# A change to a kernel

A Trainium2 kernel in Tile. Each change is traced through the code before it is run; then its result is given, and at the end why.

## The inputs

From the reference program:

~~~python
D_MODEL = 1024
BATCH = 1
SEQ = 128
DEPTH = 1
DEC_BATCH = 1
DEC_SEQ = 1024
PAST_LEN = 128
GRID_W = 64
GLA_HEADS = 4
GLA_DK = D_MODEL // 16
GLA_DV = D_MODEL // 8
GLA_LOWRANK = 16
GLA_GATE_NORM = 16.0
HGRN_HEADS = 4
HGRN_EXPAND = D_MODEL // 8
HGRN_DV = D_MODEL // 8
GLA_KW = GLA_HEADS * GLA_DK
GLA_VW = GLA_HEADS * GLA_DV
HGRN_KW = HGRN_HEADS * HGRN_EXPAND
HGRN_VW = HGRN_HEADS * HGRN_DV
IN_SIZES = (GLA_KW, GLA_KW, GLA_VW, GLA_VW, 2 * GLA_LOWRANK, HGRN_KW, 2 * HGRN_KW, HGRN_VW, HGRN_VW)
IN_WIDTH = GLA_KW * 2 + GLA_VW * 2 + 2 * GLA_LOWRANK + HGRN_KW * 3 + HGRN_VW * 2
FFN_HIDDEN = ((8 * D_MODEL // 3 + 127) // 128) * 128
CONV_W = 3
CHUNK = 16
EPS = 1e-6
kernel_name = 'hybrid_gla_hgrn2_diffusion_step'
_drawn_inputs = setup_inputs
def setup_inputs(seed: int = 0) -> dict:
    key = jax.random.key(seed)
    ks = jax.random.split(key, 24)
    n = lambda i, shape: jax.random.normal(ks[i], shape, jnp.float32)
    return {
        'x_prompt': n(0, (BATCH, SEQ, D_MODEL)),
        'x_sample': n(1, (DEC_BATCH, DEC_SEQ, D_MODEL)),
        'state_gla': 0.5 * n(2, (DEC_BATCH, DEPTH, 2, GLA_HEADS, GLA_DK, GLA_DV)),
        'state_hgrn': 0.5 * n(3, (DEC_BATCH, DEPTH, 2, HGRN_HEADS, HGRN_EXPAND, HGRN_DV)),
        'c': n(4, (DEC_BATCH, D_MODEL)),
        'c_ctx': n(5, (D_MODEL,)),
        'w_ada': 0.5 * D_MODEL ** -0.5 * n(6, (DEPTH, D_MODEL, 6 * D_MODEL)),
        'b_ada': 0.02 * n(7, (DEPTH, 6 * D_MODEL)),
        'norm1': 1.0 + 0.02 * n(8, (DEPTH, D_MODEL)),
        'norm2': 1.0 + 0.02 * n(9, (DEPTH, D_MODEL)),
        'w_in': D_MODEL ** -0.5 * n(10, (DEPTH, D_MODEL, IN_WIDTH)),
        'w_gla_up': GLA_LOWRANK ** -0.5 * n(11, (DEPTH, 2, GLA_LOWRANK, GLA_KW)),
        'b_gla': 0.1 * n(12, (DEPTH, 2, GLA_KW)),
        'hgrn_lb': 0.5 * n(13, (DEPTH + 1, 2, HGRN_KW)),
        'gla_norm': 1.0 + 0.02 * n(14, (DEPTH, GLA_DV)),
        'hgrn_norm': 1.0 + 0.02 * n(15, (DEPTH, HGRN_DV)),
        'w_out': D_MODEL ** -0.5 * n(16, (DEPTH, D_MODEL, D_MODEL)),
        'w_ffn_up': D_MODEL ** -0.5 * n(17, (DEPTH, D_MODEL, 2 * FFN_HIDDEN)),
        'ffn_conv': (CONV_W * CONV_W) ** -0.5 * n(18, (DEPTH, CONV_W, CONV_W, 2 * FFN_HIDDEN)),
        'b_ffn_conv': 0.02 * n(19, (DEPTH, 2 * FFN_HIDDEN)),
        'w_ffn_down': FFN_HIDDEN ** -0.5 * n(20, (DEPTH, FFN_HIDDEN, D_MODEL)),
        'final_norm': 1.0 + 0.02 * n(21, (D_MODEL,)),
    }
def setup_inputs(seed=0):
    import zlib
    import numpy as np
    out = dict(_drawn_inputs(seed))
    spreads = {}
    factors = {'state_gla': 8.0,
     'state_hgrn': 7.513,
     'norm2': 8.0,
     'gla_norm': 8.0,
     'hgrn_norm': 8.0,
     'b_ffn_conv': 8.0,
     'final_norm': 2.749}
    for name, (base, spread) in spreads.items():
        noise = np.random.default_rng([zlib.crc32(name.encode()), seed]).standard_normal(out[name].shape)
        drawn = base * np.exp(spread * noise) if base else spread * noise
        out[name] = __import__('jax').numpy.asarray(drawn.astype(out[name].dtype))
    for name, factor in factors.items():
        out[name] = (out[name] * factor).astype(out[name].dtype)
    return out
~~~

## The kernel

This version passes the check below. Parts that the changes do not touch are left out, as marked.

~~~python
from contextlib import ExitStack, nullcontext
from itertools import chain
import concourse.bass as bass
import concourse.tile as tile
from concourse import mybir
from concourse._compat import with_exitstack
F32 = mybir.dt.float32
F32R = mybir.dt.float32r
BF16 = mybir.dt.bfloat16
U8 = mybir.dt.uint8
AF = mybir.ActivationFunctionType
ALU = mybir.AluOpType
PSUM = bass.MemoryType.PSUM
DRAM = bass.MemoryType.DRAM
P = 128
D = 1024
NS = 1024
NT = 1152
NTILE = 9
KT = 8
BL = 384
NHID = 22
NPAIR = 11
# ... lines 24 to 29 stand in the diff
EPS = 1e-6
def aps(t, off, dims, p0=0, p1=P):
    b = t[p0:p1, off : off + 1]
    return bass.AP(b.tensor, b.offset, [list(b.ap[0])] + [list(d) for d in dims])
def flat(t):
    n = len(t.shape)
    if n == 2:
        return t
    names = " ".join("abcdef"[: n - 1])
    return t.rearrange(f"p {names} -> p ({names})")
@with_exitstack
def kernel_body(ctx: ExitStack, tc: tile.TileContext, ins, outs, stop=None):
    nc = tc.nc
    y_prompt, y_sample, new_gla, new_hgrn = outs
    def pool(stack, name, bufs, space=None, side=None):
        kw = {} if space is None else {"space": space}
        if side is not None:
            kw["side"] = side
        return stack.enter_context(tc.tile_pool(name=name, bufs=bufs, reuse_waits="tile", **kw))
    mm = nc.tensor.matmul
    anchor = {}
    def after(key):
        return tc.issue_after(anchor[key].ins) if key in anchor else nullcontext()
# ... lines 53 to 61 left out
    low_masks = mixc.tile([P, NLOW, LB], U8, name="low_masks")
# ... lines 63 to 67 left out
    scr_merged = [[dram.tile([P, 2, 2, BL], F32, name=f"scr_m{p}_{b}") for b in range(3)] for p in range(4)]
# ... lines 69 to 79 left out
    slots = {"w": [wpa], "raw": [rawp], "n": 0, "fixed": None, "raws": [], "hold": False, "held": []}
# ... lines 81 to 83 left out
    def next_raw():
        slots["raws"].append(slots["raws"].pop(0))
        return slots["raws"][-1]
    def load_w(srcs, shape, eng):
        if slots["fixed"]:
            raw = next_raw()
            hi, lo = slots["fixed"].pop(0)
            slots["fixed"].append((hi, lo))
        else:
            wp = turn("w")
            raw = turn("raw").tile([P] + shape, F32, name="raw", tag="raw")
            hi = wp["h"].tile([P] + shape, F32R, name="wh", tag="wh")
            lo = wp["l"].tile([P] + shape, F32R, name="wl", tag="wl")
        if isinstance(srcs, (list, tuple)):
            n = shape[-1] // len(srcs)
            for i, src in enumerate(srcs):
                anchor["load"] = nc.sync.dma_start(raw[..., i * n : (i + 1) * n], src)
        else:
            anchor["load"] = nc.sync.dma_start(raw, srcs)
        def split():
            nc.scalar.activation(hi, raw, AF.Copy)
            split_lo(eng, lo, raw, hi)
        if slots["hold"]:
            slots["held"].append(split)
# ... lines 108 to 141 left out
    def seq_cols(c):
        seq.append((1, lambda: w_cols(w_in, c, nc.gpsimd)))
    def seq_wide(c):
        seq.append((2, lambda: w_wide(w_in, [c], nc.gpsimd)))
    stored = set()
    def seq_w_out(*fs):
        for f in fs:
            stored.add(len(seq))
            seq.append((1, lambda f=f: split_w_out(f)))
# ... lines 151 to 177 left out
    seq.append((1, held_cols))
    n_in = len(seq)
    for f in (0, 1, 2, 7):
        seq.append((1, lambda f=f: reload_w_out(f)))
    seq.append((1, lambda: reload_w_out(0)))
# ... lines 183 to 198 left out
    def seq_product(p):
        for j in range(NPAIR):
            seq.append((1, lambda j=j: load_pair(p, j)))
    for p in (1, 2, 6):
        seq_product(p)
    seq.append((0, lambda: split_prompt()))
    for f in range(NHID):
        seq.append((1, lambda f=f: w_rows(w_down, f, nc.vector)))
# ... lines 207 to 209 left out
    def prefetch_w(limit=99):
        slots = 0
        k = pos["used"]
        while k < pos["end"] and slots + seq[k][0] <= min(limit, pos["slots"]):
            slots += seq[k][0]
            if k >= pos["issued"]:
                pos["got"].append(seq[k][1]())
# ... lines 217 to 222 left out
            prefetch_w()
        pos["used"] += 1
        return pos["got"][pos["used"] - 1]
    def next_ws(n):
        prefetch_w()
        pos["used"] += n
        return pos["got"][pos["used"] - n : pos["used"]]
    es_ps1 = ExitStack()
    ps_mm = pool(es_ps1, "ps_mm", 2, PSUM)
    ps_lv = pool(es_ps1, "ps_lv", 2, PSUM)
    ps_x = pool(es_ps1, "ps_x", 1, PSUM)
    ps_o = pool(es_ps1, "ps_o", 2, PSUM)
    ps_a = pool(es_ps1, "ps_a", 1, PSUM)
# ... lines 236 to 242 stand in the diff
    xp = pool(es0, "x", 3)
    tp = pool(es0, "t", 7)
    crow = rowp.tile([16, P], F32, name="crow")
    nc.sync.dma_start(crow[0:8, :], ins["c_ctx"].rearrange("(k p) -> k p", p=P))
    nc.sync.dma_start(crow[8:16, :], ins["c"].rearrange("o (k p) -> (o k) p", p=P))
    nc.sync.dma_start(ident, ins["ident"])
    modr = {}
    def load_bias(gi, g):
        nc.vector.memset(modr[g], 0.0)
        t = modr[g][:, :]
        pitch = list(t.ap[0])[0]
        for v in range(2):
            dst = bass.AP(t.tensor, t.offset + v * pitch, [[32 * pitch, 4], [1, 512]])
# ... lines 256 to 264 left out
    def ada_mm(ps, piece, kt, js):
        for i, j in enumerate(js):
            mm(
                ps[32 * j : 32 * j + 32, :],
# ... lines 269 to 275 left out
    def ada_finish(g, ps):
        nc.vector.tensor_tensor(modr[g], ps, modr[g], op=ALU.add)
# ... lines 278 to 304 left out
    def rstd_of(sq_pool, x, tag, junk=None):
        if junk is None:
# ... lines 307 to 310 left out
        anchor["pow"] = nc.gpsimd.tensor_tensor(st[:, 1:2], st[:, 0:1], mhalf[:, 0:1], op=ALU.pow)
# ... lines 312 to 326 left out
    for i in range(2):
        ps = (ps_a, ps_mm)[i].tile([2 * 32, 512], F32, name="ada", tag=("ada", "mm")[i])
        psA.append(ps)
        for kt in range(KT):
# ... lines 331 to 334 left out
            for j in range(2):
                mm(
                    ps[32 * j : 32 * j + 32, :],
# ... lines 338 to 390 left out
    def modulate(g, xns, s, b, hi, lo, psum, tpool, lo_eng, each=None, t_act=(), kts=range(KT)):
        for kt in kts:
# ... lines 393 to 397 left out
            parts = [(0, BL, 1)] if g < 2 else [(0, 2 * P, 1), (2 * P, BL, 0)]
            for c0, c1, v in parts:
                if kt in t_act:
                    nc.scalar.activation(
                        t[:, c0:c1], pt[:, c0:c1], AF.Identity, scale=s(kt, v), bias=b(kt, v)
                    )
                    continue
# ... lines 405 to 408 left out
            for (c0, c1, hp_), (_, _, lp_) in zip(h_, l_):
                nc.scalar.activation(hp_, t[:, c0:c1], AF.Copy)
                split_lo(lo_eng[kt % len(lo_eng)], lp_, t[:, c0:c1], hp_)
            if each is not None:
                each(kt, t)
    h1h = [[hp.tile([P, BL], F32R, name=f"h1h{k}", tag="h") for _ in range(3)] for k in range(KT)]
    h1l = [[hp.tile([P, BL], F32R, name=f"h1l{k}", tag="h") for _ in range(3)] for k in range(KT)]
    def proj_d(w, b):
        hi, lo = w
        ps = ps_mm.tile([P, BL], F32, name="mm", tag="mm")
        n = 0
        for kt in range(KT):
            for a, h in ((hi, h1h), (hi, h1l), (lo, h1h)):
                mm(ps, a[:, kt, :], h[kt][b], start=(n == 0), stop=(n == 23))
                n += 1
        return ps
    def new_pj(nm):
        return pjp.tile([P, BL], F32, name=nm, tag="pj")
    def evac(ps, nm, scale=1.0):
        t = new_pj(nm)
        nc.scalar.activation(t, ps, AF.Copy, scale=scale)
        return t
    first_q, first_k = {}, {}
    for g in (2, 1, 0):
# ... lines 433 to 436 left out
        plr = ps_mm.tile([P, BL], F32, name="mm", tag="mm")
        parts_lr = []
        def lr_part(kt, t):
            parts_lr.append((kt, t))
# ... lines 441 to 443 left out
            while parts_lr:
                kt, t = parts_lr.pop()
                j = kt % 4
                with tc.issue_after(last.ins) if last is not None else nullcontext():
                    last = mm(
# ... lines 449 to 455 left out
        for i in range(2):
            if g == 2 and i == 1:
                ada_first(1)
            modulate(
# ... lines 460 to 465 left out
                ((ps_o, "o"), (ps_lv, "lv")),
# ... lines 467 to 473 left out
        nc.scalar.activation(lrs, plr, AF.Copy)
# ... lines 475 to 483 left out
            first_k[1] = evac(proj_d(wk, 1), "kj")
            first_q[0] = evac(proj_d(wq, 0), "qj", 0.125)
            first_k[0] = evac(proj_d(wk, 0), "kj")
    mraw = wap_.tile([P, 7, P], F32, name="mraw", tag="wa")
    nc.sync.dma_start(mraw, ins["masks"])
    nc.vector.tensor_copy(masks, mraw)
    for j in range(0, P, LB):
        nc.vector.tensor_copy(low_masks[j : j + LB], mraw[j : j + LB, 0:NLOW, j : j + LB])
    es0.close()
    s2 = const.tile([P, KT, 2], F32, name="s2")
    b2 = const.tile([P, KT, 2], F32, name="b2")
    gate1, conv_c, last_head, w_late, again = {}, [], [], {}, {}
    vp = pool(es1, "v", 4)
# ... lines 497 to 506 stand in the diff
    ORDER = (2, 1, 0)
    T_ORDER = (6, 7, 8, 3, 4, 5, 0, 1, 2)
    def proj_d_steps(w, b, done):
        hi, lo = w
        ps = ps_mm.tile([P, BL], F32, name="mm", tag="mm")
        n = 0
        for kt in range(KT):
            for a, h in ((hi, h1h), (hi, h1l), (lo, h1h)):
                anchor["fill"] = mm(ps, a[:, kt, :], h[kt][b], start=(n == 0), stop=(n == 23))
                n += 1
            if kt == KT - 1:
                done(ps)
            yield 3 * BL
    def proj_t_steps(w, t, done):
        ps = ps_mm.tile([P, 2 * P], F32, name="mm", tag="mm")
        ts_ = slice(t % 3 * P, (t % 3 + 1) * P)
        n = 0
        for kt in range(KT):
            hi, lo = w[kt // 4]
            for h, a in ((h1h, hi), (h1h, lo), (h1l, hi)):
                anchor["fill"] = mm(
                    ps, h[kt][t // 3][:, ts_], a[:, kt % 4, :], start=(n == 0), stop=(n == 23)
                )
                n += 1
            if kt == KT - 1:
                done(ps)
            yield 3 * 2 * P
    def cols_steps(into, nm, scale=1.0):
        w = next_w()
        for b in ORDER:
            def done(ps, b=b):
                into[b] = evac(ps, nm, scale)
            yield from proj_d_steps(w, b, done)
    def v_steps(into):
        w = next_w()
        vs = [vp.tile([P, NTILE, P], F32, name="v", tag="v") for _ in range(2)]
        into.extend(vs)
        for t in T_ORDER:
            def done(ps, t=t):
                for i in range(2):
                    nc.scalar.activation(vs[i][:, t, :], ps[:, i * P : (i + 1) * P], AF.Copy)
            yield from proj_t_steps(w, t, done)
    def g_steps(into, norm_col):
        w = next_w()
        for b in range(3):
            def done(ps, b=b):
                g = new_pj("g")
                with after("exp"):
                    anchor["sigmoid"] = nc.scalar.activation(g, ps, AF.Sigmoid)
                nc.vector.scalar_tensor_tensor(
                    g, ps, vcol[:, norm_col : norm_col + 1], g, op0=ALU.mult, op1=ALU.mult
                )
                into[b] = g
            yield from proj_d_steps(w, b, done)
    D_COLS, V_COLS = 9 * KT * BL, 3 * NTILE * KT * 2 * P
# ... lines 562 to 564 left out
    for n in range(6):
        u = Group()
        u.gla = n < 2
        u.hd = n - 2
        u.tau = n
        u.heads = [(0, 64), (64, P)] if u.gla else [(0, P)]
        u.q, u.k, u.f, u.bb = {}, {}, {}, {}
        u.v, u.g = [], [{} for _ in u.heads]
        u.tot, u.res, u.stf, u.stb = {}, {}, {}, {}
        groups.append(u)
# ... lines 575 to 578 left out
    def fill_steps():
        early = []
        for f in range(2):
            early.append(qp.tile([P, 2, BL], F32R, name="me", tag="Q"))
# ... lines 583 to 586 left out
        conv_c.append(late.tile([P, 396], F32, name="convc"))
# ... lines 588 to 613 left out
        with tc.issue_after(held.ins):
            ws[2] = next_w()
        nc.sync.dma_start(wos[4].bitcast(F32), scr_wo[4])
        ms.append(load_merged(0, 3))
        ws.update({f: (t[:, 0, :], t[:, 1, :]) for f, t in wos.items()})
# ... lines 619 to 628 left out
        for b in range(2):
            if b == 1:
                ms = [load_merged(b, p) for p in range(4)]
            for i in range(3):
                t = 3 * b + i
                xs = flat(vp.tile([P, NTILE, P], F32, name="v", tag="v"))
# ... lines 635 to 637 left out
                for half, f in FIRST if t == 0 else [(half, f) for half in range(2) for f in range(7)]:
                    cs = slice(half * 512, (half + 1) * 512)
                    if f == 0:
                        pss[half] = ps_mm.tile([P, 512], F32, name="mm", tag="mm")
                    ps = pss[half]
                    for n, (a, wi) in enumerate(((0, 0), (0, 1), (1, 0))):
                        lhs = early[f][:, a, ts_] if b == 0 and f < 2 else ms[f // 2][:, f % 2, a, ts_]
                        anchor["fill"] = mm(ps, lhs, ws[f][wi][:, cs], start=(f + n == 0), stop=(f == 6 and n == 2))
                    if f == 6:
                        e = evp.tile([P, 512], F32, name="ev", tag="ev")
                        nc.vector.tensor_tensor(e, ps, gate[:, cs], op=ALU.mult)
                        nc.vector.tensor_tensor(e, e, xs[:, cs], op=ALU.add)
                        nc.gpsimd.dma_start(scr_pre[t][:, cs], e)
                    yield 3 * 512
                if t == 0:
                    cv = ins["ffn_conv"].rearrange("o a b (k p) -> (o a b k) p", p=P)
                    cr = flat(vp.tile([P, NTILE, P], F32, name="v", tag="v"))
# ... lines 655 to 662 left out
                if t == 4:
                    pos["end"] = n_in + 4
                    w_late.update({f: ws[f] for f in range(1, 7)})
# ... lines 666 to 668 left out
    parts = [(v_steps, (groups[0].v,), V_COLS)]
    pairs = {}
    def part_cols(into, nm, scale=1.0):
        parts.append((cols_steps, (into, nm, scale), D_COLS))
    def part_v(into):
        parts.append((v_steps, (into,), V_COLS))
    def part_g(n):
        u = groups[n]
        for i in range(len(u.heads)):
            parts.append((g_steps, (u.g[i], col["gla_norm" if u.gla else "hgrn_norm"]), D_COLS))
# ... lines 679 to 691 left out
    parts.append((fill_steps, (), FILL_COLS))
    def all_steps():
        for fn, args, _ in parts:
            yield from fn(*args)
    GOALS = [0] + [c * D_COLS for c in (5.5, 11.5, 18.1, 23.7, 28.6)] + [30 * D_COLS + FILL_COLS - REST_COLS]
    wupp = pool(es1, "wup", 1)
    def start_group(u):
        if u.gla:
# ... lines 700 to 708 left out
        for d, st, c in ((0, u.stf, 0), (1, u.stb, 7)):
            st[c] = stp.tile([P, P], F32, name="st", tag="st")
            nc.sync.dma_start(st[c], src[d])
    def gates(u, b):
        fb = fbp.tile([P, 2, BL], F32, name="fb", tag="fb")
        k = kp.tile([P, 2, BL], F32, name="k", tag="k")
        if u.gla:
# ... lines 716 to 718 left out
            for d in range(2):
                ps = ps_o.tile([P, BL], F32, name="o", tag="o")
                mm(ps, u.wup[:, d, :], lrs, start=True, stop=True)
                bc = vcol[:, col["b_gla"] + 2 * d + u.tau : col["b_gla"] + 2 * d + u.tau + 1]
                first = nc.scalar.activation(k[:, d, :], ps, AF.Abs, bias=bc)
                pss.append(ps)
                bcs.append(bc)
            with tc.issue_after(first.ins), after("sigmoid"):
                ld = nc.scalar.preload_act_table_set("natural_log_exp_and_others")
            with tc.issue_after(ld.ins):
                for d in range(2):
                    a = k[:, d, :]
                    f = fb[:, 1 - d, :]
                    nc.scalar.activation(a, a, AF.Exp, scale=-1.0)
# ... lines 733 to 735 left out
                    anchor["exp"] = nc.scalar.activation(f, f, AF.Exp, scale=1.0 / 16.0)
            nc.scalar.activation(k[:, 0, :], u.k[b], AF.Copy)
            nc.vector.tensor_copy(k[:, 1, :], u.k[b])
            return fb, k, u.k[b]
        for i, src in ((1, u.f[b]), (0, u.bb[b])):
# ... lines 741 to 743 left out
            with after("exp"):
                nc.scalar.activation(fb[:, i, :], src, AF.Sigmoid)
                nc.scalar.activation(k[:, dd, :], src, AF.Sigmoid, scale=-1.0)
            nc.vector.tensor_scalar(fb[:, i, :], fb[:, i, :], oc, lc, op0=ALU.mult, op1=ALU.add)
            nc.vector.tensor_scalar(k[:, dd, :], k[:, dd, :], oc, None, op0=ALU.mult)
        k0 = flat(sp.tile([P, 3, P], F32, name="k0", tag="S"))
        nc.gpsimd.tensor_tensor(k0, k[:, 0, :], k[:, 1, :], op=ALU.add)
        return fb, k, k0
    def levels(u, b, fb, k, k0):
        q = u.q[b]
        Q = qp.tile([P, 2, BL], F32, name="Q", tag="Q")
        Qf_, kf_, ff_ = flat(Q), flat(k), flat(fb)
        nc.vector.tensor_tensor(Q, fb, q.unsqueeze(1).to_broadcast([P, 2, BL]), op=ALU.mult)
        S = [sp.tile([P, 3, P], F32, name="S", tag="S") for _ in u.heads]
        SL = [S_[:, :, 0:LB] for S_ in S]
        u.res[b] = (S, Q)
        def halves(lev):
# ... lines 761 to 767 stand in the diff
            return t
        def update(lev):
            h, NB = halves(lev)
            mix = [[BL + h, 2], [2 * h, NB], [1, h]]
            qm = aps(Qf_, 0, mix)
            nc.vector.tensor_tensor(qm, qm, aps(ff_, 2 * h - 1, [[BL - h, 2], [2 * h, NB], [0, h]]), op=ALU.mult)
            km = aps(kf_, 0, mix)
            nc.vector.tensor_tensor(
                km, km, aps(ff_, BL + 2 * h - 1, [[-(BL + h), 2], [2 * h, NB], [0, h]]), op=ALU.mult
            )
            t2 = aps(ff_, 2 * h - 1, [[BL, 2], [2 * h, NB]])
            nc.vector.tensor_tensor(t2, t2, aps(ff_, h - 1, [[BL, 2], [2 * h, NB]]), op=ALU.mult)
        def queries(lev, src, i, j, r0, r1):
            c = i * P + j * LB
            if lev < NLOW:
                h = 1 << max(lev, 0)
                if src is not Q:
                    return src[r0:r1, c : c + LB]
                return aps(Qf_, c, [[2 * h, LB // (2 * h)], [BL + h, 2], [1, h]], r0, r1)
            w = LB << (lev - NLOW)
            o = 1 - j * LB // w % 2
            c = i * P + j * LB // (2 * w) * 2 * w + o * w
            return (src[r0:r1, o] if src is Q else src[r0:r1])[:, c : c + w]
        def burst(*parts):
            widths = [LB << max(lev - NLOW, 0) for lev, _, _ in parts]
            pss = [ps_lv.tile([P, 3 * sum(widths)], F32, name="lv", tag="lv") for _ in u.heads]
            strips, at = [], 0
            for w in widths:
                strips.append([ps[:, at : at + 3 * w].rearrange("p (i n) -> p i n", i=3) for ps in pss])
                at += 3 * w
            last = anchor.get("paced")
            with tc.high_priority(offset=BURST_AHEAD):
                for (lev, keys, src), got in zip(parts[::-1], strips[::-1]):
                    for i in range(3):
                        for j in range(P // LB):
                            js = slice(j * LB, (j + 1) * LB)
                            for ps, (r0, r1) in zip(got, u.heads):
                                with tc.issue_after(last.ins) if last is not None else nullcontext():
                                    last = mm(
                                        ps[js, i, :],
                                        keys[r0:r1, i * P + j * LB : i * P + (j + 1) * LB],
                                        queries(lev, src, i, j, r0, r1),
                                        start=True,
                                        stop=True,
                                        skip_group_check=True,
                                    )
            return strips, last
        def keep(lev, strip):
            for S_, SL_, ps in zip(S, SL, strip):
                if lev < NLOW:
                    nc.vector.copy_predicated(SL_, low_masks[:, lev : lev + 1, :].to_broadcast([P, 3, LB]), ps)
                    continue
                w = LB << (lev - NLOW)
                n = P // w
                nc.vector.copy_predicated(
                    S_.rearrange("p i (j n) -> p i j n", j=n),
# ... lines 824 to 854 stand in the diff
        for i in (2, 1, 0):
            c = 3 * b + i
            need = [d for d in range(2) if not (d == 0 and c == 7) and not (d == 1 and c == 0)]
            yield "keys", 0
            pku = ps_x.tile([P, 4, P], F32, name="x", tag="x")
            pk, pu = pku[:, 0:2, :], pku[:, 2:4, :]
            for d in need:
                nc.tensor.transpose(pk[:, d, :], k[:, d, i * P : (i + 1) * P], ident)
            kts = ktp.tile([P, 2, P], F32, name="kt", tag="kt")
            d0, d1 = need[0], need[-1] + 1
            nc.scalar.activation(kts[:, d0:d1, :], pk[:, d0:d1, :], AF.Copy)
            yield "product", 0
            for d in need:
                for v, (r0, r1) in zip(u.v, u.heads):
                    anchor["mm"] = mm(pu[r0:r1, d, :], kts[:, d, r0:r1], v[:, c, :], start=True, stop=True, skip_group_check=True)
            if c == 8:
                for d in range(2):
                    o = stp.tile([P, P], F32, name="st", tag="st")
                    nc.scalar.activation(o, pu[:, d, :], AF.Copy)
                    nc.gpsimd.dma_start(u.new(d), o)
            else:
                if 0 in need:
                    u.stf[c + 1] = stp.tile([P, P], F32, name="st", tag="st")
                    nc.scalar.activation(u.stf[c + 1], pu[:, 0, :], AF.Copy)
                if 1 in need:
                    u.stb[c - 1] = stp.tile([P, P], F32, name="st", tag="st")
# ... lines 881 to 893 left out
    def out_first(u, i, b):
        r0, r1 = u.heads[i]
        S, Q = u.res[b][0][i], u.res[b][1]
        po = ps_o.tile([P, 3, P], F32, name="o", tag="o")
        for j in range(3):
# ... lines 899 to 901 left out
            anchor["mm"] = mm(o, S[:, j, :], u.v[i][:, c, :], start=True, stop=(c == 8))
            if c < 8:
                mm(o, Q[r0:r1, 1, cs], u.stf[c][r0:r1, :], start=False, stop=False)
                anchor["mm"] = mm(o, Q[r0:r1, 0, cs], u.stb[c][r0:r1, :], start=False, stop=True)
        return out_norm(u, po)
    def out_norm(u, po):
        on = (pjp if u is groups[5] else op_).tile([P, 3, P], F32, name="on", tag="pj" if u is groups[5] else "on")
# ... lines 909 to 913 left out
        for j in range(3):
            nc.scalar.activation(on[:, j, :], po[:, j, :], AF.Copy, scale=ss[:, 1, j : j + 1])
        return on
    def out_inter(u, b):
        Q = u.res[b][1]
        pos_ = [ps_o.tile([P, 3, P], F32, name="o", tag="o") for _ in u.heads]
        for j in range(2 if b == 2 else 3):
            c = 3 * b + j
            for d, st in ((1, u.stf[c]), (0, u.stb[c])):
                for po, (r0, r1) in zip(pos_, u.heads):
                    anchor["mm"] = mm(
                        po[:, j, :],
                        Q[r0:r1, d, j * P : (j + 1) * P],
# ... lines 927 to 932 left out
    def out_scores(u, b, pos_):
        for S_, v, po in zip(u.res[b][0], u.v, pos_):
            for j in range(3):
                anchor["mm"] = mm(
                    po[:, j, :], S_[:, j, :], v[:, 3 * b + j, :], start=False, stop=(j == 2), skip_group_check=True
# ... lines 938 to 940 left out
    def out_second(u, i, b, on):
# ... lines 942 to 944 left out
        rs = flat(on)
        nc.vector.tensor_tensor(rs, pt, u.g[i][b], op=ALU.mult)
        if u is groups[5]:
            nc.scalar.activation(last_head[b][:, 0, :], rs, AF.Copy)
            split_lo(nc.vector, last_head[b][:, 1, :], rs, last_head[b][:, 0, :])
            return
        if u is groups[2] or u is groups[4]:
            hi = flat(vp.tile([P, NTILE, P], F32R, name="hi", tag="v"))[:, 0:BL]
# ... lines 953 to 955 left out
        nc.scalar.activation(hi, rs, AF.Copy)
        split_lo(nc.vector, lo, rs, hi)
        f = 2 * u.tau + i if u.gla else 4 + u.hd
        for j, part in enumerate((hi, lo)):
            nc.gpsimd.dma_start(scr_merged[f // 2][b][:, f % 2, j, :], part.bitcast(F32))
        merged_done.add((f, b))
    def out_steps(u):
        if u.gla:
            for b, (first, second) in enumerate(((7, 9), (10, 12), (15, 17)) if u.tau == 0 else ((9, 11), (12, 14), (15, 17))):
                yield "half", first
                pos_ = out_inter(u, b)
                yield "full", first
                ons = out_scores(u, b, pos_)
                for i, on in enumerate(ons):
                    yield "full", second
                    out_second(u, i, b, on)
            return
        before = None
        for b in range(3):
            yield "full", 3 + b
            on = out_first(u, 0, b)
            if before is not None:
                yield "full", 4 + b
                out_second(*before)
            before = (u, 0, b, on)
        yield "full", 7
        out_second(*before)
    class Steps:
        def __init__(self, it):
            self.it = it
            self.next = next(it, None)
        def step(self, kind, slot=99):
            if self.next is None or self.next[0] != kind or self.next[1] > slot:
                return False
            self.next = next(self.it, None)
            return True
        def drain(self):
            while self.next is not None:
                self.step(self.next[0])
# ... lines 995 to 997 left out
    def ada_load(spare=False):
        if ada_todo:
            g, kt, half = ada_todo.pop(0)
            if spare:
                piece = flat(vp.tile([P, NTILE, P], F32, name="v", tag="v"))[:, 0:1024]
                piece = piece.rearrange("p (j n) -> p j n", j=4)
            else:
                piece = rawp.tile([P, 4, 256], F32, name="raw", tag="raw")
# ... lines 1006 to 1008 left out
            ada_open.append((g, kt, half, piece))
    def ada_product():
# ... lines 1011 to 1015 left out
        for j in range(4):
            mm(
# ... lines 1018 to 1024 left out
        if kt == KT - 1 and half == 1:
            modr[g] = rawp.tile([P, 512], F32, name="modr", tag="raw")
            load_bias("ABC".index(g), g)
            nc.vector.tensor_tensor(modr[g], ada_ps[g], modr[g], op=ALU.add)
            nc.gpsimd.dma_start(scr_mod[g], modr[g])
    def drain(it):
        for _ in it:
            pass
    steps, streamed = all_steps(), 0
    def stream(goal, after):
        nonlocal streamed
        while streamed < goal:
            with tc.issue_after(after.ins) if after is not None else nullcontext():
                got = next(steps, None)
# ... lines 1039 to 1046 stand in the diff
        if n == 0:
            start_group(u)
            ready = gates(u, 2)
        if n == 5:
            anchor.pop("paced")
        for bi, b in enumerate(ORDER):
            fb, k, k0 = ready
# ... lines 1054 to 1066 stand in the diff
                    if b > 0:
                        ready = gates(u, b - 1)
                    else:
# ... lines 1070 to 1076 stand in the diff
                                while slots["held"]:
                                    slots["held"].pop(0)()
                        outs_.step("full", at)
                        if part == 1:
# ... lines 1081 to 1087 stand in the diff
            states = Steps(state_steps(u, b, k))
        outs_.drain()
        outs_ = Steps(out_steps(u))
    tail = 0
    for it in (states, outs_):
        while it.next is not None:
            it.step(it.next[0])
            tail += 1
            stream(GOALS[6] + REST_COLS * tail / 13, anchor["mm"])
    drain(steps)
    while ada_todo or ada_open:
        ada_load()
        ada_product()
    ran = {}
    def run(eng, fn):
        if ran.get("free"):
            return fn()
        with tc.issue_after(ran[eng].ins) if eng in ran else nullcontext():
            ran[eng] = fn()
    UP0 = ("11", "12", "21", "22", "s1", "s2", "s4", "s3")
    def prepare_up():
# ... lines 1109 to 1119 left out
        def split(nm, place, keep):
            hi = fbp.tile([P, 512], F32R, name="up_hi", tag="fb")
            lo = fbp.tile([P, 512], F32R, name="up_lo", tag="fb") if keep else r[place].bitcast(F32R)
            run("act", lambda: nc.scalar.activation(hi, r[place], AF.Copy))
            run("dve", lambda: split_lo(nc.vector, lo, r[place], hi))
# ... lines 1125 to 1141 left out
    es1.close()
# ... lines 1143 to 1147 left out
    pos.update(end=n_out, slots=2)
# ... lines 1149 to 1175 left out
    def gate_bc(t, js, v):
        for half, j in enumerate(js):
            pt = ps_p.tile([P, 512], F32, name="x", tag="x")
            rr = 32 * j + v
            run("pe", lambda: mm(pt, ident[:, rr : rr + 1].to_broadcast([P, P]), modr["B"], start=True, stop=True))
            run("act", lambda: nc.scalar.activation(t[:, half * 512 : (half + 1) * 512], pt, AF.Copy))
    def scaled(kt, v, dst, src):
        if kt % 2:
            run("act", lambda: nc.scalar.activation(
                dst, src, AF.Identity, scale=s2[:, kt, v : v + 1], bias=b2[:, kt, v : v + 1]
# ... lines 1186 to 1197 left out
    def half_hi(nm, n, raw):
        run("act", lambda: nc.scalar.activation(HB["h"][nm][:, :, pieces[n]], raw, AF.Copy))
# ... lines 1200 to 1235 left out
    def norm(t):
        if t > 4:
            new_xn(t)
        run("act", lambda: nc.scalar.activation(xns[t], xts[t], AF.Copy, scale=sts[t][:, 1:2]))
# ... lines 1240 to 1273 left out
    def modulate_prompt(kt):
        run("act", lambda: nc.scalar.activation(
            again["p"][:, kt, :], turned["p", kt // 4][:, kt % 4, :], AF.Identity, scale=s2[:, kt, 0:1], bias=b2[:, kt, 0:1]
        ))
    def head7(t):
        us[t] = ps_u.tile([P, D], F32, name="u", tag="u")
        ts_ = slice(t % 3 * P, (t % 3 + 1) * P)
        def fn():
            for n, (a, wi) in enumerate(((0, 0), (0, 1), (1, 0))):
                for cs in (slice(0, 512), slice(512, D)):
                    last = mm(
# ... lines 1285 to 1289 left out
    def heads(t, n0, n1):
        if n0 == 0:
            us[t] = ps_u.tile([P, D], F32, name="u", tag="u")
        def product(at):
            f = HEADS[t][at]
            for n, (a, wi) in enumerate(((0, 0), (0, 1), (1, 0))):
                lhs = last_head[2][:, a, (t - 6) * P : (t - 5) * P] if f == 7 else mhs_[t][:, f, a, :]
                for cs in (slice(0, 512), slice(512, D)):
                    last = mm(
                        us[t][:, cs], lhs, w_late[f][wi][:, cs], start=(at + n == 0), stop=(at == 7 and n == 2)
                    )
            return last
        for at in range(n0, n1):
            run("pe", lambda: product(at))
# ... lines 1304 to 1390 left out
    for nm, fs in (("b22", (3, 4)), ("t2", (5, 6))):
        for x, f in zip("hl", fs):
# ... lines 1393 to 1442 left out
    accs.update({i: accp.tile([P, NT], F32, name=f"acc{i}") for i in (1, 3)})
    tmp.update({i: accs[i][:, 0:1024].rearrange("p (k n) -> p k n", k=4) for i in (1, 3)})
# ... lines 1445 to 1448 left out
    def next_slots(now, before22):
        for x in range(4):
            r2, r1 = [now["s1"], before22], [now["s4"], now["21"]]
            new = dict(zip(("21", "22"), r2 if x % 2 == 0 else r2[::-1]))
            new.update(zip(("11", "12"), r1 if x < 2 else r1[::-1]))
            if (new["21"] < new["11"]) == (new["22"] < new["12"]):
                new.update(s1=now["11"], s4=now["s2"], s2=now["12"], s3=now["s3"])
                yield new
# ... lines 1457 to 1469 left out
    SLOT = plan_slots([dict(zip(("21", "22", "11", "12", "s1", "s4", "s2", "s3"), (6, 7, 4, 0, 3, 8, 2, 5)))])
    def sorted_by_slot(c, names):
        return sorted(names, key=lambda nm: SLOT[c][nm])
    def at(c, nm):
# ... lines 1474 to 1477 left out
    def load_row(c, row):
        for half in range(2):
            c0 = c * P if row == 1 else HID + c * P
            nc.sync.dma_start(
                at(c, f"{row}{half + 1}"),
                w_up[half * 512 : (half + 1) * 512, c0 : c0 + P].rearrange("(k p) c -> p k c", p=P),
            )
    def split_parts(c, names):
# ... lines 1486 to 1489 left out
        raw = flat(t[:, first : first + len(ss)])
        dims = [[1, 512]] if len(ss) == 1 else [[(ss[1] - ss[0]) * 512, 2], [1, 512]]
        hi, lo = (aps(flat(W[k]), ss[0] * 512, dims) for k in "hl")
        if len(ss) == 2:
            raw = raw.rearrange("p (s n) -> p s n", s=2)
        return lambda: nc.scalar.activation(hi, raw, AF.Copy), lambda eng: split_lo(eng, lo, raw, hi)
# ... lines 1496 to 1499 left out
    def weight_sums(c, eng):
        r = {nm: at(c, nm) for nm in SLOT[c]}
# ... lines 1502 to 1505 left out
    def up_product(dst, c, a, b, start, stop, kts=range(4)):
        n = 3 * kts[0]
        for kt in kts:
            for x, y in (("h", "h"), ("h", "l"), ("l", "h")):
                last = mm(
# ... lines 1511 to 1525 left out
    def load_first(nm, dst=None):
        for i, x in enumerate("hl"):
            to = dst[x] if dst else W[x][:, SLOT[0][nm]]
            nc.sync.dma_start(flat(to).bitcast(F32), scr_up[i][:, UP0.index(nm)])
# ... lines 1530 to 1547 left out
    def prompt_work():
# ... lines 1549 to 1551 left out
        run("act", lambda: nc.scalar.activation(HB["h"]["p"], again["p"], AF.Copy))
# ... lines 1553 to 1559 left out
    def second_sum(to, a, b, op, eng):
        return eng.tensor_tensor(at(1, to), at(1, a), at(1, b), op=op)
# ... lines 1562 to 1573 left out
    def first_sums():
        F, S = u[0]
# ... lines 1576 to 1578 left out
        run("dve", lambda: tt(S[:, 512:NS], S[:, 0:512], copies["p5"], op=ALU.add))
# ... lines 1580 to 1589 left out
    def conv_tiles(c):
# ... lines 1591 to 1596 left out
        used.append(ab)
# ... lines 1598 to 1612 left out
    def sum_copy(i, src):
        sums_todo.append(lambda: nc.gpsimd.dma_start(sums[i], src))
    def sum_add(i, src):
        for q in range(0, P, 32):
            qs = slice(q, q + 32)
            sums_todo.append(lambda qs=qs: nc.gpsimd.dma_start(sums[i][qs], src[qs], accum_op=ALU.add))
# ... lines 1619 to 1626 left out
    def conv_rows(u, ch, acc, ra=0, rb=NROW):
        wc = lambda t: convc[:, t * 44 + ch : t * 44 + ch + 1]
        bc = vcol[:, col["conv_b"] + ch : col["conv_b"] + ch + 1]
        anchor["rows"] = nc.scalar.activation(
            acc[:, ra * GRID : rb * GRID], u[:, ra * GRID : rb * GRID], AF.Identity, bias=bc, scale=wc(4)
# ... lines 1632 to 1634 left out
        for dy in (-1, 0, 1):
            for dx in (-1, 0, 1):
                if dy == 0 and dx == 0:
                    continue
# ... lines 1639 to 1650 left out
    def conv_prompt(pp, ch, acc):
        wc = lambda t: convc[:, t * 44 + ch : t * 44 + ch + 1]
        bc = vcol[:, col["conv_b"] + ch : col["conv_b"] + ch + 1]
        nc.scalar.activation(acc[:, NS:NT], pp, AF.Identity, bias=bc, scale=wc(4))
# ... lines 1655 to 1663 left out
    def copy(c, nm, src):
        fn = lambda: nc.scalar.activation(copies[nm], src, AF.Copy)
        if c == 0:
            return run("act", fn)
        anchor["copy"] = fn()
# ... lines 1669 to 1690 left out
    def up_prompt(c, half):
        pk = pks[c]
        a, b = sorted(SLOT[c][f"{row}{half + 1}"] for row in (1, 2))
        def products():
            for kt in range(4):
                for n, (h, x) in enumerate((("h", "h"), ("h", "l"), ("l", "h"))):
                    last = mm(
                        pk,
                        HB[h]["p"][:, 4 * half + kt, :],
                        aps(flat(W[x]), a * 512 + kt * P, [[(b - a) * 512, 2], [1, P]]),
# ... lines 1701 to 1706 left out
    def prompt_columns(c):
# ... lines 1708 to 1714 left out
        with after("conv") if c < 2 else nullcontext():
            conv_prompt(pp[:, 1 if up_first else 0, :], c, acc[c][0])
            conv_prompt(pp[:, 0 if up_first else 1, :], 22 + c, acc[c][1])
    def second_conv(c):
        with tc.issue_after(anchor["conv"].ins):
            conv_rows(u[c][1], 22 + c, acc[c][1])
    def second_gate(c):
        accg, accu = acc[c]
        with after("p1") if c == 0 else nullcontext():
            nc.scalar.activation(accg, accg, AF.Silu)
        gs[c] = accg
        last = nc.gpsimd.tensor_tensor(accg, accg, accu, op=ALU.mult)
        nc.gpsimd.dma_start(scr_g[c], accg)
        if sums_todo and c > 0:
            with tc.issue_after(last.ins):
# ... lines 1730 to 1737 left out
    for c in range(NHID + 1):
# ... lines 1739 to 1742 left out
        if c == 0:
            u[0].append(ps_u.tile([P, NS], F32, name="u", tag="u"))
# ... lines 1745 to 1778 left out
        if c > 0:
            if last_c:
                up(c, 3, range(2))
            u[c].append(ps_u.tile([P, NS], F32, name="u", tag="u"))
            up(c, 1)
            if c == 1:
                anchor["p1"] = anchor["copy"]
# ... lines 1786 to 1800 left out
        if c and n:
            with tc.issue_after(anchor["p1"].ins) if c == 1 else nullcontext():
# ... lines 1803 to 1806 left out
        F, S = u[c]
# ... lines 1808 to 1819 left out
        copy_pt = lambda: nc.scalar.activation(pt_t, pks[c], AF.Copy)
        if c == 0:
            run("act", copy_pt)
            with tc.issue_after(ran["act"].ins), tc.issue_after(ran["dve"].ins):
                anchor["conv"] = conv_rows(F, c, acc[c][0])
            ran["act"] = anchor["rows"]
        else:
            copy_pt()
        if c > 0 and n:
            with tc.issue_after(anchor["copy"].ins) if c == 1 else nullcontext():
                split_slots(n, ("s2", "s4"), nc.gpsimd)
        if c == 1:
            with tc.issue_after(anchor["copy"].ins):
                split_slots(n, ("21", "22"), nc.gpsimd)
            load_row(n + 1, 2)
        if c > 0:
            if not last_c:
                up(c, 7)
            nc.vector.tensor_tensor(S[:, 512:NS], S[:, 0:512], copies["p5"], op=ALU.add)
        if c > 0:
            anchor["conv"] = conv_rows(F, c, acc[c][0])
# ... lines 1841 to 1853 left out
    slots["fixed"] = [tuple(flat(W[k][:, a : a + 2]) for k in "hl") for a, _ in last_pairs(SLOT)]
    slots["fixed"] += [tuple(wpc.tile([P, D], F32R, name=f"w{k}{i}") for k in "hl") for i in range(3)]
    slots["raws"] = [flat(t[:, 2 * i : 2 * i + 2]) for t in (ra, sr) for i in range(2)]
    slots["raws"] += [wpc.tile([P, D], F32, name=f"raw{i}") for i in range(2)]
    pos.update(end=len(seq), slots=6)
# ... lines 1859 to 1866 left out
    def load_gates():
        for v in (1, 0):
            gate2[v] = gpp.tile([P, D], F32, name=f"gate2_{v}")
            for half in range(2):
                rr = 32 * (2 + half) + v
                with tc.issue_after(anchor["load"].ins):
# ... lines 1873 to 1876 left out
    def split_prompt():
        for c0 in range(0, NHID, 8):
# ... lines 1879 to 1883 left out
            nc.scalar.activation(g_ph[:, cs], raw, AF.Copy)
            split_lo(nc.vector, g_pl[:, cs], raw, g_ph[:, cs])
    def load_y(t):
        ys[t] = yp.tile([P, D], F32, name=f"y{t}", tag=f"y{4 if t == 8 else t}")
        with tc.issue_after(anchor["load"].ins):
# ... lines 1889 to 1897 left out
    def square(t, half, cs=None, to=None):
        fs = cs or HF[half]
        to = half if to is None else to
        junk = ep.tile([P, 512], BF16, name="junk2", tag="junk2")[:, 0 : fs.stop - fs.start]
        nc.scalar.activation(junk, ys[t][:, fs], AF.Square, accum_out=sq[t][:, to : to + 1])
    def finish_root(t, first, parts=None):
        q = sq[t]
        nc.vector.tensor_scalar(q[:, 2:3], q[:, first : first + 1], 1.0 / D, EPS, op0=ALU.mult, op1=ALU.add)
        for i in parts or (1 - first,):
            nc.vector.scalar_tensor_tensor(q[:, 2:3], q[:, i : i + 1], 1.0 / D, q[:, 2:3], op0=ALU.mult, op1=ALU.add)
        nc.gpsimd.tensor_tensor(q[:, 3:4], q[:, 2:3], mhalf[:, 0:1], op=ALU.pow)
        nc.scalar.activation(ys[t][:, HF[first]], ys[t][:, HF[first]], AF.Copy, scale=q[:, 3:4])
    def finish_rest(t, first):
        y, q, last = ys[t], sq[t], 1 - first
# ... lines 1912 to 1920 left out
    def load_norm():
        with tc.issue_after(anchor["load"].ins):
            nc.sync.dma_start(fn, ins["final_norm"].rearrange("(o d) -> o d", o=1).to_broadcast([P, D]))
    def product(banks, start, stop, done, tail=0, head=0, beside={}, last=None):
        for js in ([tuple(range(head))] if head else []) + [(j,) for j in range(head, NPAIR - tail)] + ([tuple(range(NPAIR - tail, NPAIR))] if tail else []):
            ws = [next_w() for _ in js] if len(js) == 1 else next_ws(len(js))
            if js[0] in beside:
                beside[js[0]]()
            for i in range(4):
                ts_ = slice(i * P, (i + 1) * P)
                cols = pieces if last and i == 3 and js[-1] == NPAIR - 1 else (slice(0, 512),)
                for cs in cols:
                    for j, w in zip(js, ws):
                        for n, (a, b) in enumerate(((0, 0), (0, 1), (1, 0))):
                            with tc.issue_after(anchor["down"].ins) if j < head else nullcontext():
                                anchor["down"] = mm(
# ... lines 1937 to 1947 left out
    def copy_bank(into, nm):
        def done(i):
            into[i] = cp.tile([P, 512], F32, name=nm, tag=nm)
            nc.scalar.activation(into[i], xb[i], AF.Copy)
        return done
    def bank(pool_, nm):
        return [p.tile([P, 512], F32, name=nm, tag=nm) for p in pool_ for _ in range(2)]
    xb = bank(ps_b, "xb")
    anchor["down"] = ran["pe"]
# ... lines 1957 to 1973 left out
    for c in range(NHID):
# ... lines 1975 to 1977 left out
        for n, (a, w) in enumerate(((g_ph, hi), (g_ph, lo), (g_pl, hi))):
            for half in range(2):
                mm(yb[half], a[:, c, :], w[:, HF[half]], start=(c == 0 and n == 0), stop=(c == NHID - 1 and n == 2))
# ... lines 1981 to 2001 left out
    def last_piece(i, cs):
# ... lines 2003 to 2005 left out
        if cs.start:
            with tc.issue_after(added.ins):
                finish_rest(i - 1, 0)
            finish_root(i, 0, parts=(1, 4))
# ... lines 2010 to 2022 left out
def _constants():
# ... lines 2024 to 2027 left out
    for lev in range(7):
        m[:, lev, :] = (x >> lev) == 1
# ... lines 2030 to 2036 left out
def build(nc, shapes, outs_kind="ExternalOutput", stop=None):
    ins = {
        n: nc.dram_tensor(f"in_{n}_dram", s, dt, kind="ExternalInput").ap() for n, (s, dt) in shapes.items()
    }
    outs = [
        nc.dram_tensor(f"out_{i}_dram", s, F32, kind="ExternalOutput").ap() for i, (s, _) in enumerate(_OUTS)
# ... lines 2043 to 2045 left out
def kernel(**inputs):
# ... lines 2047 to 2051 left out
    arrays.update(_constants())
# ... lines 2053 to 2056 left out
~~~

## The check

Each version is built for the chip and then run in the instruction-level simulator with its race detector on. The run must end, and the outputs must be finite and agree with the reference within bounds. A version can fail by a data race, a semaphore race, a deadlock, NaN or inf, wrong values, a read of memory that it has not written, or a refusal by the build. The simulator fills memory that was never written with NaN and refuses most reads of bytes that still belong to an earlier tile. Tile gives a tile its slot at its first write; tiles of one tag take their slots in the order in which the code first writes them, while other ready work may be reordered; a deadlock over slots is found when the kernel is built.

## Change 1, to the kernel above

~~~diff
--- before.py
+++ after.py
@@ -24,6 +24,7 @@
 HID = 2816
 GRID = 64
 BURST_AHEAD = 1000
+BURSTS = {True: (2, 4, 6), False: (2, 6)}
 NLOW = 5
 LB = 32
 NROW = 16
@@ -236,7 +237,7 @@
     es_h = ExitStack()
     hp = pool(es_h, "h1", 48, side="right")
     es1 = ExitStack()
-    pjp = pool(es1, "pj", 13)
+    pjp = pool(es1, "pj", 11)
     es0 = ExitStack()
     rowp = pool(es0, "rows", 1)
     wap_ = pool(es0, "wa", 12)
@@ -497,10 +498,9 @@
     fbp = pool(es1, "fb", 2)
     kp = pool(es1, "k", 2)
     ktp = pool(es1, "kt", 2)
-    mp = pool(es1, "m15", 3)
-    stp = pool(es1, "stt", 23)
+    stp = pool(es1, "stt", 20)
     qp = pool(es1, "q", 5)
-    sp = pool(es1, "s", 8)
+    sp = pool(es1, "s", 14)
     op_ = pool(es1, "on", 3)
     sm = pool(es1, "small", 4)
     BN = [slice(b * BL, (b + 1) * BL) for b in range(3)]
@@ -761,7 +761,7 @@
             return 1 << lev, BL >> (lev + 1)
         def mixed(src, lev):
             h, NB = halves(lev)
-            t = mp.tile([P, BL], F32, name="m15", tag="m15")
+            t = flat(sp.tile([P, 3, P], F32, name="m15", tag="S"))
             nc.scalar.activation(
                 aps(t, 0, [[2 * h, NB], [h, 2], [1, h]]), aps(src, 0, [[2 * h, NB], [BL + h, 2], [1, h]]), AF.Copy
             )
@@ -824,31 +824,35 @@
                     masks[:, lev : lev + 1, :].rearrange("p o (j n) -> p o j n", j=n).to_broadcast([P, 3, n, w]),
                     ps.unsqueeze(2).to_broadcast([P, 3, n, w]),
                 )
-        k_0 = mixed(kf_, 0)
-        (diag, s0), last = burst((-1, k0, q), (0, k_0, Q))
-        for SL_, ps in zip(SL, diag):
-            nc.scalar.activation(SL_, ps, AF.Copy, scale=2.0 if u.gla else 1.0)
-        keep(0, s0)
-        update(0)
-        yield last
-        for lev in (1, 3, 5):
-            ka, qa = mixed(kf_, lev), mixed(Qf_, lev)
-            update(lev)
-            kb = mixed(kf_, lev + 1)
-            yield last
-            strips, last = burst((lev, ka, qa), (lev + 1, kb, Q))
-            for n in range(2):
-                keep(lev + n, strips[n])
-            update(lev + 1)
-            if lev == 3:
-                for S_, SL_ in zip(S, SL):
-                    for j in range(LB, P, LB):
-                        nc.scalar.activation(S_[j : j + LB, :, j : j + LB], SL_[j : j + LB], AF.Copy)
-            if lev == 5:
+        def place():
+            for S_, SL_ in zip(S, SL):
+                for j in range(LB, P, LB):
+                    nc.scalar.activation(S_[j : j + LB, :, j : j + LB], SL_[j : j + LB], AF.Copy)
+        last = None
+        parts = [(-1, k0, q)]
+        for lev in range(7):
+            if lev in BURSTS[u.gla]:
+                parts.append((lev, mixed(kf_, lev), Q))
+                strips, last = burst(*parts)
+                for (at, _, _), strip in zip(parts, strips):
+                    if at < 0:
+                        for SL_, ps in zip(SL, strip):
+                            nc.scalar.activation(SL_, ps, AF.Copy, scale=2.0 if u.gla else 1.0)
+                        continue
+                    if at == NLOW:
+                        place()
+                    keep(at, strip)
+                parts = []
+                update(lev)
+            else:
+                parts.append((lev, mixed(kf_, lev), mixed(Qf_, lev)))
+                update(lev)
+            if lev == 6:
                 tl = sm.tile([P, 2, 3], F32, name="tl", tag="tl")
                 nc.vector.tensor_copy(tl, aps(ff_, P - 1, [[BL, 2], [P, 3]]))
                 u.tot[b] = tl
             yield last
+            last = None
         yield last
     def state_steps(u, b, k):
         tl = u.tot[b]
@@ -1039,8 +1043,10 @@
             if got is None:
                 return
             streamed += got
+    def behind(last):
+        return tc.issue_after(last.ins) if last is not None else nullcontext()
     none = Steps(iter(()))
-    states, outs_, ready = none, none, None
+    states, outs_, ready, last = none, none, None, None
     for n, u in enumerate(groups):
         if not u.gla:
             u.v = [u.vpair[u.hd % 2]]
@@ -1054,13 +1060,13 @@
             lv = levels(u, b, fb, k, k0)
             for slot in range(8):
                 at = 8 * bi + slot
-                last = anchor["mm"] = next(lv)
+                last = anchor["mm"] = next(lv) or last
                 if (2, 0, 6) <= (n, bi, slot) < (5, 0, 0) and slot % 2 == 0:
-                    with tc.issue_after(last.ins):
+                    with behind(last):
                         with tc.high_priority(offset=BURST_AHEAD):
                             ada_product()
                         ada_load(spare=(n, bi) >= (2, 2))
-                with tc.issue_after(last.ins):
+                with behind(last):
                     outs_.step("half", at)
                     states.step("product")
                 if slot == 5 and (b > 0 or n < 5):
@@ -1070,7 +1076,7 @@
                         start_group(groups[n + 1])
                         ready = gates(groups[n + 1], 2)
                 for part in range(2):
-                    with tc.issue_after(last.ins):
+                    with behind(last):
                         if part == 0:
                             states.step("keys")
                             if n == 5:
@@ -1081,7 +1087,7 @@
                             outs_.step("full", at)
                     goal = GOALS[n] + (GOALS[n + 1] - GOALS[n]) * (16 * bi + 2 * slot + part + 1) / 48
                     stream(goal, None if n == bi == 0 else anchor["mm"] if n == 5 else last)
-                    if n < 5 and slot % 2 == 0 and part == 1:
+                    if n < 5 and slot + 2 in BURSTS[u.gla] and part == 1:
                         anchor["paced"] = anchor["fill"]
             drain(lv)
             states.drain()
~~~

### Trace

1. The hunks, in order.
 - `BURSTS` is new: levels 2, 4, 6 for GLA groups and 2, 6 for HGRN groups.
 - `pjp` (tag `pj`) goes from 13 to 11 buffers.
 - Pool `mp` goes (3 buffers), `stp` goes 23 to 20, and `sp` (tag `S`) goes 8 to 14.
 - `mixed` now takes its tile from tag `S`.
 - `levels` gathers parts over several levels and bursts them into one `lv` PSUM tile per head; `place()` moves before `keep(5)`; the yields may be `None`.
 - `behind(last)` replaces `tc.issue_after(last.ins)`, and `last` starts as `None`.
 - The loop takes `next(lv) or last`.
 - `paced` is set at slots with `slot + 2 in BURSTS[u.gla]`.

2. SBUF space. A `[P, 384]` or `[P, 3, 128]` F32 tile is 1536 bytes per partition, and an `st` tile is 512. Freed: 2*1536 + 3*1536 + 3*512 = 9216. Added: 6*1536 = 9216. Net growth is zero, so this closes.

3. PSUM width of a burst. `ps_lv.tile([P, 3 * sum(widths)])`, with `widths = LB << max(lev - NLOW, 0)`. Levels -1, 0, 1, 2 give 3*128 = 384 columns. HGRN levels 3, 4, 5, 6 give 3*(32+32+32+64) = 480. GLA levels 5, 6 give 288. All are within the 512 fp32 columns of a bank. The matmuls write disjoint column strips, each with start and stop, and nothing accumulates, so clearing a bank's written-bits harms no strip. Closed.

4. Do the level values change? At each level the key mix and the query mix are taken before `update(lev)`, and the burst level reads `Q` before its own update. Level 0 now also uses a mixed query; its layout `[[2h, NB], [h, 2], [1, h]]` from step `BL + h` matches the direct pattern in `queries`. `place()` runs after `keep(4)` and before `keep(5)`, so the low blocks are copied before levels 5 and 6 overwrite masked entries. Values agree.

5. Yields and `None`. The new generator yields seven times in the loop and once after, eight in all, matching `range(8)`. In group 0, slots 0 and 1, `last` is `None`; `behind` takes it, `states` and `outs_` are empty, and `stream` gets `None` for `n == bi == 0`. `anchor["fill"]` exists by slot 0, part 1, since that goal is positive. Closed on the printed lines.

6. `pj` at 11. The parts list is left out, so exact liveness cannot be formed. With q and k now read until the slot-2 burst, waiting is plausible, but a cycle does not follow from the printed lines. `stp` at 20: a group holds `stf` 0..7 and `stb` 0..7, 16 tiles, plus two initial states of the next group, 18. That fits as far as the printed writes show.

7. Tag `S` at 14: who holds it? The tag now serves `k0` (one per HGRN block), each block's score tiles `S` (one per head), and all mixes. Score tiles live until `out_scores` or `out_first`, which run in the following group. In the old code, group 2 needed six old score tiles, one new, and one `k0`: 8, the old constant exactly. That supports this count.

8. GLA after GLA, group 1, bi 0. Six score tiles of group 0, then mixes 0k, 0q, 1k, 1q, 2k make 11, and two new score tiles make 13. Later bursts need three mixes: 6 + 2 + 3 = 11. Fits.

9. HGRN after GLA, group 2, bi 0 (b = 2). `out_steps(groups[1])` has `tau == 1`, hence `((9, 11), (12, 14), (15, 17))`. Its first yield is `"half", 9`, and `step` refuses when `self.next[1] > slot`. For at = 0..7 nothing runs, so all six score tiles of group 1 stay held.
 - Slots 0 to 2: 6 + `k0` + 5 mixes = 12, then `S` = 13. The burst at slot 2 frees `k0` and the five mixes, leaving 7.
 - Slots 3, 4, 5: each runs `parts.append((lev, mixed(kf_, lev), mixed(Qf_, lev)))`, since 3, 4, 5 are not in `(2, 6)`. Six mixes: 13 held.
 - Slot 5 also calls `ready = gates(u, b - 1)`, which writes `k0` from tag `S`: 14 held.
 - Slot 6: `parts.append((lev, mixed(kf_, lev), Q))` needs a fifteenth tile.

10. Can one of the 14 be released first?
 - The six mixes are read only by the slot-6 burst. It runs `zip(parts[::-1], strips[::-1])`, so level 6 comes first, reading the missing mix, and each later matmul sits in `tc.issue_after(last.ins)` behind it. None of the level 3 to 5 reads can run earlier.
 - The new `k0` is read by the next block's first burst. That also needs next-block mixes, and tiles of one tag are first written in code order, so those mixes follow the blocked one.
 - This block's `S` is still to receive levels 3 to 6 from this very burst.
 - The first old score tiles are released by `out_scores` of group 1 at slot 9. That call stands in `with behind(last):`. At slots 7 to 9 `next(lv)` returns `None` or the same instruction, so `last` is the slot-6 burst's final matmul. The PE matmuls of `out_scores` are thus held behind that burst.

11. The cycle: the level-6 mix waits for an `S` slot; the slot waits for `out_scores`, for this burst or for a later block; `out_scores` waits by `issue_after` for the burst; and the burst's first matmul waits for the level-6 mix. Could high priority or reordering break it? `tc.high_priority` only orders ready work, and no member is ready. Could `k0` be written after the mix? Code order puts `gates` in slot 5 before `next(lv)` of slot 6, so no.

12. HGRN after HGRN: three old score tiles + one + seven mixes + `k0` = 12, which fits. The shortage is confined to the GLA-to-HGRN handover in group 2.

13. Weighing: values, PSUM width and space hold, and `pj` stays undecided. The fault in steps 9 to 11 is one slot short on every schedule and would be met by the slot allocator while building. The forecast is a deadlock over tag `S`, at level 6 of the first HGRN block.

Verdict before the run: it deadlocks (chance of passing: 5 in 100).

### Result

The version deadlocked.

~~~text
DeadlockException: Deadlock detected!
Tile fb_5112 (needed by I-5114, InstActivation from kernel.py::745) is waiting for a slot of tag 'fb' (without tag= or offset=, a tile's tag is its name) of pool 'fb' (bufs=2); all of that tag's slots are held by fb_4087, fb_4562.
Tile v_5329 (needed by I-5330, InstDMACopy from kernel.py::1012) is waiting for a slot of tag 'v' (without tag= or offset=, a tile's tag is its name) of pool 'v' (bufs=4); all of that tag's slots are held by v_2032, v_2033, v_4194, v_4195.
Tile k_5113 (needed by I-5115, InstActivation from kernel.py::746) is waiting for a slot of tag 'k' (without tag= or offset=, a tile's tag is its name) of pool 'k' (bufs=2); all of that tag's slots are held by k_4088, k_4563.
Tile m15_4627 (needed by I-4628, InstActivation from kernel.py::765) is waiting for a slot of tag 'S' of pool 's' (bufs=14); all of that tag's slots are held by S_2518, S_2519, S_3096, S_3097, S_3710, S_3711, S_4259, k0_4572, m15_4463, m15_4465, m15_4515, m15_4517, m15_4555, m15_4557.
Tile raw_4844 (needed by I-4847, InstDMACopy from kernel.py::103) is waiting for a slot of tag 'raw' (without tag= or offset=, a tile's tag is its name) of pool 'raw' (bufs=2); all of that tag's slots are held by raw_4690, raw_4754.
If the tiles on a line above must be live at the same time, raise bufs= for their tag or give some of them another tag.
  line 2060, in kernel: build(nc, {n: (a.shape, mybir.dt.from_np(a.dtype)) for n, a in arrays.items()})
  line 2050, in build: with tile.TileContext(nc, schedule_with_timeline_sim=True) as tc:
~~~

## Trying a fix

Steps 9 to 11 found this fault: m15_4627 is the level-6 mix, and its fourteen holders are the six old S tiles, S_4259, k0_4572 and six mixes. The fb, v, k and raw lines likely follow from it. One mix fewer must be live in that block.

~~~diff
--- before.py
+++ after.py
@@ -750,4 +750,6 @@
         nc.gpsimd.tensor_tensor(k0, k[:, 0, :], k[:, 1, :], op=ALU.add)
         return fb, k, k0
+    def burst_levels(u, b):
+        return BURSTS[u.gla or (u is groups[2] and b == 2)]
     def levels(u, b, fb, k, k0):
         q = u.q[b]
@@ -832,5 +834,5 @@
         parts = [(-1, k0, q)]
         for lev in range(7):
-            if lev in BURSTS[u.gla]:
+            if lev in burst_levels(u, b):
                 parts.append((lev, mixed(kf_, lev), Q))
                 strips, last = burst(*parts)
@@ -1088,5 +1090,5 @@
                     goal = GOALS[n] + (GOALS[n + 1] - GOALS[n]) * (16 * bi + 2 * slot + part + 1) / 48
                     stream(goal, None if n == bi == 0 else anchor["mm"] if n == 5 else last)
-                    if n < 5 and slot + 2 in BURSTS[u.gla] and part == 1:
+                    if n < 5 and slot + 2 in burst_levels(u, b) and part == 1:
                         anchor["paced"] = anchor["fill"]
             drain(lv)
~~~

The handover block now bursts at levels 2, 4 and 6, so tag S peaks there at 13, then 10 and 11. The following block holds at most 14 even before slot 12 releases two tiles. No pool grows, and the burst widths stay within 384 columns. The remaining risk is pj at 11 in the HGRN groups, whose fill order is partly left out and which the first deadlock may have hidden. Chance of passing: 72 in 100.

The patched version passed the check.

The run confirms that one block with three bursts removes the build deadlock, and that `pj` at 11 suffices; the patched version was not run on a chip. The patch cures the fault and gives up the two-burst form in that block only. A fifteenth slot would also break the cycle, so "One mix fewer must be live" is too strong; it would take 1536 more bytes per partition, and the printed lines do not show whether SBUF has them free. "within 384 columns" holds for the patched block; other HGRN blocks reach 480. Speed was not timed.

## Why change 1 failed

The rule that decides the case is Tile's: tiles of one tag share `bufs` slots and are first written in code order, so a waiting tile needs a holder whose release does not depend on it. Before the change the mixes had their own pool, `mp = pool(es1, "m15", 3)`, and the 8 slots of `S` served only `k0` and score tiles, so waiting mixes never competed with the score tiles of the previous group.

On a chip. The build stops while the instructions are being ordered, so no program exists and nothing reaches a chip.

The trace in hindsight. Steps 9 to 11 decided it and hold: the count of held slots, the missing mix, and `out_scores` placed behind the burst.

Step 6 leaves printed writes out. It says "18. That fits as far as the printed writes show". The printed writes also include `o = stp.tile([P, P], F32, name="st", tag="st")` twice at `c == 8`, so counting these two as well gives 16 + 2 + 2 = 20, the full pool. The answer that the tiles fit stands, and the verdict did not rest on it.

Step 6 also left tag `pj` open because the parts list is left out. The patched version keeps `pjp` at 11 and `stp` at 20 and passes, which settles both.

To carry over. When temporary tiles move into the tag of longer-lived ones and bursts grow, count that tag's live tiles at each handover between groups, including a prefetched tile such as `k0`, and check whether the step that frees the old ones is ordered behind the burst that needs the new slot.
